# A change to a kernel

A Trainium2 kernel in Tile. Each change is traced through the code before it is run; then its result is given, and at the end why.

## The inputs

From the reference program:

~~~python
D_MODEL = 1024
BATCH = 1
SEQ = 512
DEPTH = 1
HGRN_KDIM = 128
HGRN_VDIM = 128
HGRN_HEADS = D_MODEL // HGRN_KDIM
HGRN_WIDTH = HGRN_HEADS * HGRN_KDIM
GLA_CHUNK = 64
SG_CHUNK = 128
SG_GROUP_CH = 128
SG_GROUPS = D_MODEL // SG_GROUP_CH
SG_WIDTH = SG_GROUPS * SG_GROUP_CH
IN_SPLITS = (HGRN_WIDTH, HGRN_WIDTH, HGRN_WIDTH, HGRN_WIDTH, HGRN_WIDTH,
             SG_WIDTH, SG_WIDTH, SG_WIDTH, D_MODEL, D_MODEL)
IN_WIDTH = 5 * HGRN_WIDTH + 3 * SG_WIDTH + 2 * D_MODEL
RMS_EPS = 1e-6
LN_EPS = 1e-5
LB_FLOOR = 1e-20
CHUNK = 64
MIX_WIDTH = D_MODEL
POOL_WIDTH = MIX_WIDTH // 2
POOL_WINDOWS = (2, 4, 8, 16)
POOL_GROUP = POOL_WIDTH // len(POOL_WINDOWS)
ATTN_HEADS = 8
HEAD_DIM = (MIX_WIDTH - POOL_WIDTH) // ATTN_HEADS
ATTN_WIDTH = ATTN_HEADS * HEAD_DIM
IDX_HEADS = 8
IDX_DIM = 64
TOPK_MAX = 256
Q_BLOCK = 128
ROPE_THETA = 10000.0
MEM_TOKENS = 256
MEM_HEADS = 4
MEM_HEAD_DIM = 128
MEM_WIDTH = MEM_HEADS * MEM_HEAD_DIM
N_GROUPS = 4
EXPERTS_PER_GROUP = 8
def setup_inputs(seed=0):
    out = dict(first_inputs(seed))
    for name, value in second_inputs(seed + 1).items():
        if name != "x":
            out[name + "_2"] = value
    return out
def setup_inputs(seed=0):
    import zlib
    import numpy as np
    out = dict(_drawn_inputs(seed))
    spreads = {}
    factors = {'ln_b': 3.783,
     'q_norm_2': 5.612,
     'k_norm_2': 4.76,
     'idx_k_norm_2': 3.475,
     'xattn_norm_2': 5.247,
     'mem_norm_2': 4.311,
     'xattn_q_norm_2': 5.267,
     'xattn_k_norm_2': 7.776,
     'router_group_b_2': 19.16,
     'router_expert_b_2': 35.247,
     'ffn_norm_2': 8.0}
    for name, (base, spread) in spreads.items():
        noise = np.random.default_rng([zlib.crc32(name.encode()), seed]).standard_normal(out[name].shape)
        drawn = base * np.exp(spread * noise) if base else spread * noise
        out[name] = __import__('jax').numpy.asarray(drawn.astype(out[name].dtype))
    for name, factor in factors.items():
        out[name] = (out[name] * factor).astype(out[name].dtype)
    return out
~~~

## The kernel

This version passes the check below. Parts that the changes do not touch are left out, as marked.

~~~python
import concourse.bass as bass
import concourse.tile as tile
from concourse import mybir
F32 = mybir.dt.float32
F32R = mybir.dt.float32r
BF = mybir.dt.bfloat16
I32 = mybir.dt.int32
U8 = mybir.dt.uint8
AF = mybir.ActivationFunctionType
OP = mybir.AluOpType
AX = mybir.AxisListType
PSUM = bass.MemoryType.PSUM
DRAM = bass.MemoryType.DRAM
S = 512
D = 1024
NEG = -3.0e38
GONE = -3.3e38
NOTOK = 1024.0
def host_consts():
    import numpy as np
    c = {}
    p = np.arange(128)
# ... lines 23 to 42 left out
def ap_of(t, off, dims):
    return bass.AP(tensor=t.tensor, offset=t.offset + off, ap=[t.ap[0]] + [list(d) for d in dims])
def body(tc, I, out, dbg=None, upto=99):
    with tc.tile_pool(name="sb", bufs=1) as sb, tc.tile_pool(name="ps", bufs=2, space=PSUM) as ps, \
            tc.tile_pool(name="dr", bufs=1, space=DRAM) as dr:
        program(tc, I, out, sb, ps, dr, dbg, upto)
def program(tc, I, out, sb, ps, dr, dbg, upto):
    nc = tc.nc
    def dump(name, ap):
        if dbg is not None and name in dbg:
            nc.sync.dma_start(dbg[name], ap)
    def c1(shape, name, dt=F32):
        return sb.tile(shape, dt, name=name)
    def a16(name, dt=F32, shape=(128, 8, 512)):
        return sb.tile(list(shape), dt, name=name, tag="a16", bufs=6)
    def w2(name, shape=(128, 512), dt=F32, bufs=4):
        return sb.tile(list(shape), dt, name=name, tag="s2", bufs=bufs)
    def s4(name, shape=(128, 2, 512), dt=F32):
        return sb.tile(list(shape), dt, name=name, tag="s4", bufs=8)
    def row_bc(ap1, n, name, tag="s4", bufs=8, q=None):
        t = sb.tile([128, n], F32, name=name, tag=tag, bufs=bufs)
        (q or nc.scalar).dma_start(t, bass.AP(tensor=ap1.tensor, offset=ap1.offset, ap=[[0, 128], [1, n]]))
        return t
    def col(ap1, k, name, tag=None, q=None):
        t = sb.tile([128, k], F32, name=name, tag=tag or name, bufs=6 if tag else 1)
        (q or nc.scalar).dma_start(t, bass.AP(tensor=ap1.tensor, offset=ap1.offset, ap=[[1, 128], [128, k]]))
        return t
    mhalf = c1([128, 32], "mhalf")
# ... lines 71 to 74 left out
    def load_x(i):
        xt = s4(f"x{i}", (128, D))
        nc.sync.dma_start(xt, I["x"][0, i * 128:(i + 1) * 128, :])
        xts.append(xt)
    for i in range(2):
        load_x(i)
        if i == 0:
            nw = row_bc(I["norm_w"], D, "nw", q=nc.sync)
            csq = c1([128, 3, 128], "csq")
            nc.sync.dma_start(csq, I["c_sq"])
    ident, adm, iota = csq[:, 0, :], csq[:, 1, :], csq[:, 2, :]
    pend = []
    def flush(keep=0):
        while len(pend) > keep:
            pend.pop(0)()
    def rstd_of(ss, n, k, eps, name):
        r = sb.tile([128, k], F32, name=name, tag="rstd", bufs=6)
        nc.gpsimd.tensor_scalar(r, ss, 1.0 / n, eps, OP.mult, OP.add)
        nc.gpsimd.tensor_tensor(r, r, mhalf[:, :k], OP.pow)
        return r
    def split(src, hi, lo, gain=None, eng=None):
        if gain is None:
            nc.scalar.activation(hi, src, AF.Copy)
            (eng or nc.vector).tensor_tensor(lo, src, hi.bitcast(F32), OP.subtract)
        else:
            nc.scalar.activation(hi, src, AF.Copy, scale=gain)
            nc.vector.scalar_tensor_tensor(lo, src, gain, hi.bitcast(F32), OP.mult, OP.subtract)
    def load_w(src, c0, n, name, kb=8, dst=None, eng=None):
        ncol = src.shape[1]
        if dst is None:
            w = sb.tile([128, 2, kb, n], F32R, name=name, tag="w16", bufs=2)
            dst = (w[:, 0], w[:, 1])
        hi, lo = dst
        k2 = kb // 2
        for b in range(2):
            raw = sb.tile([128, k2, n], F32, name=f"{name}_r{b}", tag="wr", bufs=2)
            nc.sync.dma_start(raw, bass.AP(tensor=src.tensor, offset=src.offset + c0 + b * k2 * 128 * ncol,
                                           ap=[[ncol, 128], [128 * ncol, k2], [1, n]]))
            split(raw, hi[:, b * k2:(b + 1) * k2], lo[:, b * k2:(b + 1) * k2], eng=eng)
        return hi, lo
    def mm3(o, ah, al, bh, bl, first=True, last=True):
        nc.tensor.matmul(o, ah, bh, start=first, stop=False)
        nc.tensor.matmul(o, ah, bl, start=False, stop=False)
        nc.tensor.matmul(o, al, bh, start=False, stop=last)
    def pmm(name):
        return ps.tile([128, 512], F32, name=name, tag="mm", bufs=3)
    def psm(name):
        return ps.tile([128, 512], F32, name=name, tag="sm", bufs=3)
    def ptp(name):
        return ps.tile([128, 512], F32, name=name, tag="tp", bufs=2)
    def proj_T(o, w, c0, act, kb=8, m=128):
        for k in range(kb):
            mm3(o, w[0][:, k, c0:c0 + m], w[1][:, k, c0:c0 + m], act[0][:, k, :], act[1][:, k, :],
                k == 0, k == kb - 1)
    def proj_tok(o, act, i, w, c0, n, ks, kw=None, first=True, last=True):
        kw = ks if kw is None else kw
        for j, (k, k2) in enumerate(zip(ks, kw)):
            mm3(o, act[0][:, k, i * 128:(i + 1) * 128], act[1][:, k, i * 128:(i + 1) * 128],
                w[0][:, k2, c0:c0 + n], w[1][:, k2, c0:c0 + n],
                first and j == 0, last and j == len(ks) - 1)
    def to_T(src, i, dst, nk=8):
        for k0 in range(0, nk, 4):
            p = ptp(f"tp_{dst[0].tensor.name}_{i}_{k0}")
            for k in range(4):
                nc.tensor.transpose(p[:, k * 128:(k + 1) * 128], src[:, (k0 + k) * 128:(k0 + k + 1) * 128], ident)
            pv = p.rearrange("p (k t) -> p k t", k=4)
            split(pv, dst[0][:, k0:k0 + 4, i * 128:(i + 1) * 128], dst[1][:, k0:k0 + 4, i * 128:(i + 1) * 128])
    def sumsq(src, name):
        scr = w2(name + "_s", (128, D), BF)
        ss = sb.tile([128, 1], F32, name=name + "_q", tag="ss", bufs=4)
        nc.scalar.activation(scr, src, AF.Square, accum_out=ss)
        return ss
    def norm_tile(dst, src, wb, name, eps=1e-6):
        r = rstd_of(sumsq(src, name), D, 1, eps, name + "_r")
        nc.vector.scalar_tensor_tensor(dst, src, r, wb, OP.mult, OP.mult)
    def e8(name, shape, dt=F32):
        return sb.tile(list(shape), dt, name=name, tag="e8", bufs=3)
# ... lines 152 to 176 left out
    cmask = sb.tile([128, 6, 64], U8, name="cmask", tag="cm", bufs=1)
# ... lines 178 to 181 left out
    V = a16("V", F32, (128, 4, 1024))
    y = V
    st = {}
    def gla_proj(h):
        hp, j = divmod(h, 2)
        c0 = h * 128
        if j == 0:
# ... lines 189 to 198 left out
            for jj in range(2):
                G = a16(f"G{h + jj}", F32, (128, 8, 512))
                T = e8(f"T{h + jj}", (128, 2048))
# ... lines 202 to 215 left out
            for jj in range(2):
# ... lines 217 to 221 left out
                nc.vector.scalar_tensor_tensor(q, p, float(128 ** -0.5), s, OP.mult, OP.mult)
    def gla_gate(hp):
        wg = load_w(w_in, 4 * D + hp * 256, 256, f"wga{hp}")
        gate = s4(f"gate{hp}", (128, 4, 256))
        for ip in range(2):
            p = pmm(f"pg{hp}_{ip}")
            for ii in range(2):
                proj_tok(p[:, ii * 256:(ii + 1) * 256], hT, 2 * ip + ii, wg, 0, 256, range(8))
            gv = gate[:, 2 * ip:2 * ip + 2, :]
            pv = p.rearrange("p (i c) -> p i c", i=2)
            nc.scalar.activation(gv, pv, AF.Sigmoid)
            nc.vector.tensor_tensor(gv, gv, pv, OP.mult)
        st["gate", hp] = gate
    def gla_scores(h):
# ... lines 236 to 249 left out
        def blocks(kt, qt, name, other=0):
            p = psm(name)
            for c in range(4):
                for j in range(2):
                    k0, q0 = c * 128 + j * 64, c * 128 + (j ^ other) * 64
                    nc.tensor.matmul(p[64 * j:64 * j + 64, c * 64:c * 64 + 64], kt[:, k0:k0 + 64], qt[:, q0:q0 + 64],
                                     start=True, stop=True)
            return p[:, 0:256].rearrange("p (c t) -> p c t", c=4)
        def put(src, other, copy):
            for j in range(2):
                js = slice(64 * j, 64 * j + 64)
                copy(ap_of(G[js], 2048 + (j ^ other) * 64, [[128, 4], [1, 64]]), src[js])
# ... lines 262 to 264 left out
        B = w2(f"B{h}", (128, 4, 64))
        nc.scalar.activation(B, pl, AF.Copy)
        def widen(m):
            nb = 256 // m
            a, sa = toff[m]
            nc.vector.tensor_tensor(
                ap_of(G, 0, [[512, 2], [2 * m, nb], [1, m]]), ap_of(G, 0, [[512, 2], [2 * m, nb], [1, m]]),
                ap_of(T, a + 1, [[sa, 2], [2, nb], [0, m]]), OP.mult)
            nc.vector.tensor_tensor(
                ap_of(G, 1024 + m, [[512, 2], [2 * m, nb], [1, m]]),
                ap_of(G, 1024 + m, [[512, 2], [2 * m, nb], [1, m]]),
                ap_of(T, a + sa, [[-sa, 2], [2, nb], [0, m]]), OP.mult)
# ... lines 277 to 313 left out
    def gla_out(h):
        G, T, q = st[h]
        hp, j = divmod(h, 2)
        sm = st["sm", h]
        gate = st["gate", hp]
        po = psm(f"po{h}")
# ... lines 320 to 328 left out
        ss = sb.tile([128, 4], F32, name=f"oss{h}", tag="ss4", bufs=2)
# ... lines 330 to 336 left out
    def sg_input():
# ... lines 338 to 349 left out
        for i in range(4):
            bst = sb.tile([128, 2, 6], F32, name=f"bst{i}", tag="bst", bufs=2)
# ... lines 352 to 390 left out
    wsT = sb.tile([128, 8, 128], F32, name="wsT", tag="s4", bufs=8)
# ... lines 392 to 420 left out
    yd = dr.tile([2 * S, D], F32, name="yd")
# ... lines 422 to 424 left out
    SC = float(128 ** -0.5)
# ... lines 426 to 431 left out
        pend.append(lambda i=i, xt=xt: to_T(xt, i, (mmT[:, 0], mmT[:, 1])))
# ... lines 433 to 436 left out
    ctok = sb.tile([128, 4], F32, name="ctok", tag="rstd", bufs=6)
    nc.scalar.dma_start(ctok, I["c_tok"])
    rbf = sb.tile([128, 3, 128], BF, name="rbf", tag="cm", bufs=1)
# ... lines 440 to 448 left out
    vm = kvm[:, 1].rearrange("p (i c) -> p i c", i=2)
    def head_norm(p, name, nh, hd):
        t = s4(name)
        nc.scalar.activation(t[:, 0, :], p, AF.Square)
        ss = sb.tile([128, nh], F32, name=name + "_q", tag="ss8", bufs=4)
        nc.vector.tensor_reduce(ss, t[:, 0, :].rearrange("p (h v) -> p h v", h=nh), AX.X, OP.add)
        r = rstd_of(ss, hd, nh, 1e-6, name + "_r")
        nc.vector.tensor_tensor(t[:, 1, :].rearrange("p (h v) -> p h v", h=nh),
                                p.rearrange("p (h v) -> p h v", h=nh), ap_of(r, 0, [[1, nh], [0, hd]]), OP.mult)
        return t
# ... lines 459 to 468 left out
        def turn():
            tp = ptp(f"tkm{c}")
            for h in range(2):
                for i in range(2):
                    nc.tensor.transpose(tp[:, h * 256 + i * 128:h * 256 + i * 128 + 128],
                                        kn[:, i * 256 + h * 128:i * 256 + h * 128 + 128], ident)
            nc.scalar.activation(kmT[:, 2 * c:2 * c + 2, :], tp.rearrange("p (h m) -> p h m", h=2), AF.Copy,
                                 scale=gq[:, 0:1])
# ... lines 477 to 498 left out
    def load_w4(src, name, eng=None):
        ws = [load_w(src, c * 256, 256, f"{name}{c}", eng=eng) for c in range(2)]
        hi, lo = a16(name + "_H", F32R), a16(name + "_L", F32R)
        for c in range(2):
            ws.append(load_w(src, 512 + c * 256, 256, f"{name}{2 + c}",
                             dst=(hi[:, :, c * 256:(c + 1) * 256], lo[:, :, c * 256:(c + 1) * 256]), eng=eng))
        return ws
    def residual(i, c, n, p, xt):
        nc.vector.tensor_tensor(xt[:, c * n:(c + 1) * n], p, xt[:, c * n:(c + 1) * n], OP.add)
    x1d = dr.tile([S, D], F32, name="x1d")
    x2d = dr.tile([S, D], F32, name="x2d")
# ... lines 510 to 518 left out
        def normed(ii):
            i = 2 * ip + ii
            norm_tile(xt[ii], xt[ii], fw, f"nf_{i}")
            nc.sync.dma_start(x1d[i * 128:(i + 1) * 128, :], xt[ii])
            norm_tile(xt[ii], xt[ii], nw, f"n2_{i}")
            pend.append(lambda i=i, x=xt[ii]: to_T(x, i, h2T))
# ... lines 525 to 550 left out
    def rope_gain(ap1, name, t):
        g = row_bc(ap1, 64, name + "_g", tag="s2", bufs=4)
        nc.vector.tensor_tensor(t[:, 0], rope[:, 0], ap_of(g, 0, [[0, 4], [1, 64]]), OP.mult)
        nc.vector.tensor_tensor(t[:, 1, :, 0:32], rope[:, 1, :, 0:32], ap_of(g, 32, [[0, 4], [1, 32]]), OP.mult)
        nc.vector.tensor_tensor(t[:, 1, :, 32:64], rope[:, 1, :, 32:64], ap_of(g, 0, [[0, 4], [1, 32]]), OP.mult)
# ... lines 556 to 578 left out
    sc1 = sb.tile([128, 256], F32, name="sc1", tag="sc1", bufs=1)
    scs = [None, sc1, ksc[:, 1024:1408], ksc[:, 1408:1920]]
    def load_qk(off, c, name):
        return load_w(w_in2, off + c * 256, 256, f"w{name}{c}")
    def qk_unit(w, c, ip, name, tab, norm, put):
        p = pmm(f"p{name}{c}_{ip}")
        for ii in range(2):
            proj_tok(p[:, ii * 256:(ii + 1) * 256], h2T, 2 * ip + ii, w, 0, 256, range(8))
        if norm:
            x = head_norm(p, f"{name}n{c}_{ip}", 8, 64)
        else:
            x = s4(f"{name}x{c}_{ip}")
            nc.scalar.activation(x[:, 1, :], p, AF.Copy)
        ro = rotate(x, tab, 2 * ip, 2, 4, f"{name}o{c}_{ip}", None)
        def turn():
            tp = ptp(f"t{name}{c}_{ip}")
            for pp in range(2):
                for ii in range(2):
                    nc.tensor.transpose(tp[:, pp * 256 + ii * 128:pp * 256 + ii * 128 + 128],
                                        ro[:, ii * 256 + pp * 128:ii * 256 + pp * 128 + 128], ident)
            put(tp.rearrange("p (a t) -> p a t", a=2), c, ip)
        pend.append(turn)
    def put_qi(tp, c, ip):
        nc.scalar.activation(qiT[:, 2 * c:2 * c + 2, ip * 256:(ip + 1) * 256], tp, AF.Copy)
    def put_k(tp, c, ip):
        nc.scalar.activation(kT[:, 2 * c:2 * c + 2, ip * 256:(ip + 1) * 256], tp, AF.Copy)
    def put_q(tp, c, ip):
        nc.scalar.activation(qT[:, 2 * c:2 * c + 2, ip * 256:(ip + 1) * 256], tp, AF.Copy)
# ... lines 607 to 609 left out
    turns = pend[2:]
# ... lines 611 to 631 left out
    kss = sb.tile([128, 4], F32, name="kss", tag="ss8", bufs=4)
# ... lines 633 to 637 left out
    def turn_kz():
        tp = ptp("tkz")
        for i in range(4):
            nc.tensor.transpose(tp[:, i * 128:(i + 1) * 128], kz[:, i].rearrange("p a c -> p (a c)"), ident)
        nc.scalar.activation(kiT, tp, AF.Copy)
    pend.append(turn_kz)
    bias = [adm] + [None] * 3
    def score(i):
        n = 128 * (i + 1)
        acc = scs[i]
        for h in range(8):
            p = psm(f"ps{i}_{h}")
            hs = slice(64 * (h % 2), 64 * (h % 2) + 64)
            nc.tensor.matmul(p[:, :n], qiT[hs, h // 2, i * 128:(i + 1) * 128], kiT[hs, :n], start=True, stop=True)
            rl = w2(f"rl{i}_{h}")
            nc.scalar.activation(rl[:, :n], p[:, :n], AF.Relu)
            if h == 0:
                nc.vector.tensor_scalar(acc, rl[:, :n], wi[:, i, 0:1], 0.0, OP.mult, OP.add)
            else:
                nc.vector.scalar_tensor_tensor(acc, rl[:, :n], wi[:, i, h:h + 1], acc, OP.mult, OP.add)
        nc.vector.tensor_tensor(acc[:, n - 128:n], acc[:, n - 128:n], adm, OP.add)
        bias[i] = acc
    def topk(i):
        acc = bias[i]
        for rd in range(16):
            m8 = sb.tile([128, 8], F32, name=f"m8_{i}_{rd}", tag="m8", bufs=6)
            nc.vector.max(m8, acc)
            nc.vector.match_replace(acc, m8, acc, NEG)
        nc.vector.tensor_scalar(acc, acc, NEG, -1e30, OP.is_gt, OP.mult)
    wk = load_qk(1024, 0, "k")
    qk_unit(wk, 0, 0, "k", rk, True, put_k)
    flush(1)
    score(1)
    qk_unit(wk, 0, 1, "k", rk, True, put_k)
    flush(1)
    score(2)
    wk = load_qk(1024, 1, "k")
    for ip in range(2):
        qk_unit(wk, 1, ip, "k", rk, True, put_k)
        flush(1)
    score(3)
    pcat = a16("pcat", F32R, (128, 2, 4, 512))
    cnt = c1([128, 4, 16], "cnt")
    nc.sync.dma_start(cnt, bass.AP(tensor=I["c_cnt"].tensor, offset=0, ap=[[0, 128], [16, 4], [1, 16]]))
    psc = col(I["pool_scale_2"], 4, "psc", q=nc.sync)
    pw = w2("pw", (128, 4, 128))
    nc.scalar.dma_start(pw, I["pool_w_2"][0].rearrange("g c d -> c g d"))
    pool_in = []
    def pool_unit(c):
        w = load_w(w_in2, c * 256, 256, f"wpu{c}", eng=nc.gpsimd)
        for j in range(2):
            g = 2 * c + j
            p = pmm(f"ppu{g}")
            proj_T(p, w, j * 128, h2T)
            ub = s4(f"pool{g}")
            cs, mx, win = ub[:, 0, :], ub[:, 1, :], 2 << g
            u = w2(f"poolu{g}")
            nc.scalar.activation(u, p, AF.Copy)
            nc.vector.tensor_tensor_scan(cs, u, u, 0.0, OP.add, OP.bypass)
            nc.gpsimd.tensor_tensor(mx[:, win:], cs[:, win:], cs[:, :512 - win], OP.subtract)
            nc.gpsimd.tensor_tensor(mx[:, :win], cs[:, :win], cnt[:, g, :win], OP.mult)
            nc.gpsimd.tensor_tensor(mx[:, :win], mx[:, :win], u[:, :win], OP.subtract)
            nc.vector.scalar_tensor_tensor(mx[:, win:], mx[:, win:], 1.0 / win, u[:, win:], OP.mult, OP.subtract)
            pool_in.append(mx)
            yield
    def pool_out(g):
        pp_ = psm(f"ppm{g}")
        nc.tensor.matmul(pp_, pw[:, g, :], pool_in[g], start=True, stop=True)
        split(pp_, pcat[:, 0, g, :], pcat[:, 1, g, :], psc[:, g:g + 1])
# ... lines 707 to 712 left out
    def v_unit(c, ip):
        p = pmm(f"pvv{c}_{ip}")
        for ii in range(2):
            proj_tok(p[:, ii * 256:(ii + 1) * 256], h2T, 2 * ip + ii, wv2[c], 0, 256, range(8))
        nc.scalar.activation(v[:, 2 * ip:2 * ip + 2, c * 256:(c + 1) * 256],
                             p.rearrange("p (i c) -> p i c", i=2), AF.Copy)
# ... lines 719 to 723 left out
    acat = a16("acat", F32R, (128, 2, 4, 512))
    def attend(i):
        n = 128 * (i + 1)
        po = []
        for pr in range(4):
            pm_ = s4(f"pm{i}_{pr}")
            mx = sb.tile([128, 8], F32, name=f"mx{i}_{pr}", tag="mx8", bufs=6)
            for hh in range(2):
                h = 2 * pr + hh
                p = psm(f"pS{i}_{h}")
                hs = slice(64 * hh, 64 * hh + 64)
                nc.tensor.matmul(p[:, :n], qT[hs, pr, i * 128:(i + 1) * 128], kT[hs, pr, :n], start=True, stop=True)
                nc.vector.tensor_tensor_reduce(out=pm_[:, hh, :n], in0=p[:, :n], in1=bias[i][:, :n], scale=1.0,
                                               scalar=NEG, op0=OP.add, op1=OP.max, accum_out=mx[:, hh:hh + 1])
            nc.scalar.activation(mx[:, 2:4], mx[:, 0:2], AF.Copy, scale=-0.125)
            for hh in range(2):
                nc.scalar.activation(pm_[:, hh, :n], pm_[:, hh, :n], AF.Exp, bias=mx[:, 2 + hh:3 + hh], scale=0.125,
                                     accum_out=mx[:, 4 + hh:5 + hh])
            nc.vector.reciprocal(mx[:, 6:8], mx[:, 4:6])
            for hh in range(2):
                nc.scalar.activation(pm_[:, hh, :n], pm_[:, hh, :n], AF.Copy, scale=mx[:, 6 + hh:7 + hh])
            def gather(pr=pr, pm_=pm_):
                if pr == 0:
                    po.append(pmm(f"pat{i}"))
                pt = s4(f"PT{i}_{pr}")
                for hh in range(2):
                    tp = ptp(f"tP{i}_{pr}_{hh}")
                    for j in range(i + 1):
                        nc.tensor.transpose(tp[:, j * 128:(j + 1) * 128], pm_[:, hh, j * 128:(j + 1) * 128], ident)
                    if hh:
                        nc.scalar.activation(pt[:, hh, :n], tp[:, :n], AF.Copy)
                    else:
                        nc.vector.tensor_copy(pt[:, hh, :n], tp[:, :n])
                for j in range(i + 1):
                    for hh in range(2):
                        h = 2 * pr + hh
                        nc.tensor.matmul(po[0][64 * hh:64 * hh + 64, pr * 128:(pr + 1) * 128],
                                         v[:, j, h * 64:(h + 1) * 64], pt[:, hh, j * 128:(j + 1) * 128],
                                         start=j == 0, stop=j == i)
                if pr == 3:
                    split(po[0].rearrange("p (a t) -> p a t", a=4), acat[:, 0, :, i * 128:(i + 1) * 128],
                          acat[:, 1, :, i * 128:(i + 1) * 128])
            pend.append(gather)
            yield
    def fill_first():
        for c in range(2):
            v_unit(c, 1)
            yield
        for c in range(2):
            yield from pool_unit(c)
            if c == 0:
                topk(3)
        for g in range(4):
            pool_out(g)
        yield
    fill = fill_first()
    for i in range(2):
        for _ in attend(i):
            next(fill, None)
            flush(2)
        if i == 0:
            topk(2)
    for _ in fill:
        pass
    wrt = w2("wrt", (128, 8, 40))
    nc.gpsimd.memset(wrt[:, :, 4:8], 0.0)
# ... lines 790 to 802 left out
    def mix_out(ip):
        xt = [s4(f"xs{2 * ip + ii}", (128, D)) for ii in range(2)]
        for ii in range(2):
            i = 2 * ip + ii
            nc.sync.dma_start(xt[ii], x1d[i * 128:(i + 1) * 128, :])
        def part(p, i, c):
            proj_tok(p, (pcat[:, 0], pcat[:, 1]), i, wo2[c], 0, 256, range(4), last=False)
            proj_tok(p, (acat[:, 0], acat[:, 1]), i, wo2[c], 0, 256, range(4), range(4, 8), first=False)
        def normed(ii):
            i = 2 * ip + ii
            nc.sync.dma_start(x2d[i * 128:(i + 1) * 128, :], xt[ii])
            h = s4(f"h3_{i}", (128, D))
            norm_tile(h, xt[ii], nwx, f"n3_{i}")
            turns.append(lambda i=i, x=h: to_T(x, i, h3T))
        if ip == 0:
            for c in range(4):
                p = pmm(f"pwo2{c}_{ip}")
                for ii in range(2):
                    part(p[:, ii * 256:(ii + 1) * 256], 2 * ip + ii, c)
                for ii in range(2):
                    residual(2 * ip + ii, c, 256, p[:, ii * 256:(ii + 1) * 256], xt[ii])
                yield
            for ii in range(2):
                normed(ii)
        else:
            for ii in range(2):
                for c2 in range(2):
                    p = pmm(f"pwo2{c2}_{ip}_{ii}")
                    for c in range(2):
                        part(p[:, c * 256:(c + 1) * 256], 2 * ip + ii, 2 * c2 + c)
                    residual(2 * ip + ii, c2, 512, p, xt[ii])
                    yield
                normed(ii)
    turns = []
    fill = mix_out(0)
    for i in range(2, 4):
        for k, _ in enumerate(attend(i)):
            flush(2)
            if k % 2 or i == 3:
                next(fill, None)
    flush()
    for _ in fill:
        pass
    h3T = (a16("h3T_h", F32R), a16("h3T_l", F32R))
    for _ in mix_out(1):
        pass
    for f in turns[:2]:
        f()
    pend.extend(turns[2:])
    if dbg is not None and "x2" in dbg:
        nc.sync.dma_start(dbg["x2"], x2d.rearrange("(i p) d -> p i d", p=128))
    if upto <= 2:
        return
# ... lines 856 to 858 left out
    def load_gu(e, name, tag="a16", steps=False):
        gu = sb.tile([128, 2, 8, 256], F32, name=f"gu{name}", tag=tag, bufs=6 if tag == "a16" else 2)
        if name in ("0", "1"):
            fetch = [lambda c=c, w=w: nc.sync.dma_start(gu[:, c], w[e].rearrange("(k p) f -> p k f", p=128))
                     for c, w in enumerate((wge, wue))]
        else:
            fetch = [lambda c=c, w=w: nc.sync.dma_start(gu[:, c].rearrange("p k f -> p (k f)"),
                                                        w[e].rearrange("(p k) f -> p (k f)", p=128))
                     for c, w in enumerate((wge, wue))]
        if steps:
            return gu, fetch
        for f in fetch:
            f()
        return gu
    def load_dn(es, name, tag, steps=False):
        if tag == "wr":
            dn = [sb.tile([128, D], F32, name=f"dn{name}_{f}", tag="wr", bufs=2) for f in range(2)]
# ... lines 876 to 878 left out
        else:
            t = sb.tile([128, len(es), 2, D], F32, name=f"dn{name}", tag=tag, bufs=3 if tag == "e8" else 2)
# ... lines 881 to 889 left out
    PLACES = ((("a16", "a16"), ("e8", "e8")), (("a16", "a16"), ("w16",)), (("a16", "w16"), ("e8", "wr")))
    gus = [load_gu(e, str(e)) for e in range(4)]
    qm = e8("qm", (128, 4, 512))
    wxq = [load_w(I["xattn_wq_2"][0], c * 256, 256, f"wxq{c}") for c in range(2)]
    def xq_unit(c, ip):
        p = pmm(f"pxq{c}_{ip}")
        for ii in range(2):
            proj_tok(p[:, ii * 256:(ii + 1) * 256], h3T, 2 * ip + ii, wxq[c], 0, 256, range(8))
        qn = head_norm(p, f"xqn{c}_{ip}", 4, 128)[:, 1, :]
        def turn():
            tp = ptp(f"txq{c}_{ip}")
            for h in range(2):
                for ii in range(2):
                    nc.tensor.transpose(tp[:, h * 256 + ii * 128:h * 256 + ii * 128 + 128],
                                        qn[:, ii * 256 + h * 128:ii * 256 + h * 128 + 128], ident)
            nc.scalar.activation(qm[:, 2 * c:2 * c + 2, ip * 256:(ip + 1) * 256],
                                 tp.rearrange("p (a t) -> p a t", a=2), AF.Copy)
        pend.append(turn)
    for c in range(2):
        xq_unit(c, 0)
    turns = pend[2:]
    del pend[2:]
    flush()
    pend.extend(turns)
    for c in range(2):
        xq_unit(c, 1)
        flush(2)
    wxo = [load_w(I["xattn_wo_2"][0], c * 512, 512, f"wxo{c}", kb=4) for c in range(2)]
    fx = a16("fx", F32, (128, 4, D))
    nc.sync.dma_start(fx, x2d.rearrange("(i p) d -> p i d", p=128))
    gus.append(load_gu(4, "4"))
    oT = {}
    def xatt(i):
        po = []
        for hp in range(2):
            p = psm(f"pxs{i}_{hp}")
            for hh in range(2):
                h = 2 * hp + hh
                nc.tensor.matmul(p[:, hh * 256:(hh + 1) * 256], qm[:, h, i * 128:(i + 1) * 128], kmT[:, h, :],
                                 start=True, stop=True)
            mx = sb.tile([128, 8], F32, name=f"xmx{i}_{hp}", tag="mx8", bufs=6)
            nc.vector.tensor_reduce(mx[:, 0:2], p.rearrange("p (h m) -> p h m", h=2), AX.X, OP.max)
            nc.vector.tensor_scalar(mx[:, 2:4], mx[:, 0:2], -1.0, None, OP.mult)
            pept = s4(f"xpe{i}_{hp}")
            pe, pt = pept[:, 0, :], pept[:, 1, :]
            for hh in range(2):
                nc.scalar.activation(pe[:, hh * 256:(hh + 1) * 256], p[:, hh * 256:(hh + 1) * 256], AF.Exp,
                                     bias=mx[:, 2 + hh:3 + hh], accum_out=mx[:, 4 + hh:5 + hh])
            nc.vector.reciprocal(mx[:, 6:8], mx[:, 4:6])
            for hh in range(2):
                nc.vector.tensor_scalar(pe[:, hh * 256:(hh + 1) * 256], pe[:, hh * 256:(hh + 1) * 256],
                                        mx[:, 6 + hh:7 + hh], None, OP.mult)
            def gather(hp=hp, pe=pe, pt=pt):
                if hp == 0:
                    po.append(pmm(f"pxo{i}"))
                tp = ptp(f"txp{i}_{hp}")
                for a in range(4):
                    nc.tensor.transpose(tp[:, a * 128:(a + 1) * 128], pe[:, a * 128:(a + 1) * 128], ident)
                nc.vector.tensor_copy(pt, tp)
                for hh in range(2):
                    h = 2 * hp + hh
                    for a in range(2):
                        nc.tensor.matmul(po[0][:, h * 128:(h + 1) * 128], vm[:, a, h * 128:(h + 1) * 128],
                                         pt[:, hh * 256 + a * 128:hh * 256 + a * 128 + 128],
                                         start=a == 0, stop=a == 1)
                if hp == 1:
                    o2 = s4(f"oT{i}", (128, 2, 4, 128), F32R)
                    oT[i] = (o2[:, 0], o2[:, 1])
                    split(po[0].rearrange("p (a t) -> p a t", a=4), o2[:, 0], o2[:, 1])
            pend.append(gather)
            yield
    CAP = 64
    x3d = dr.tile([S, D], F32, name="x3d")
    rs = c1([128, 4], "rs")
    rb = e8("rb", (128, 2048))
    rbo = [0]
    def carve(*shape):
        n = 1
        for x in shape:
            n *= x
        o, rbo[0] = rbo[0], rbo[0] + n
        assert rbo[0] <= 2048
        dims, step = [], n
        for x in shape:
            step //= x
            dims.append([step, x])
        return ap_of(rb, o, dims)
    lg = carve(4, 40)
    def cross_out(i):
        xt = fx[:, i, :]
        scr = w2(f"n4_{i}_s", (128, 512), BF)
        ss = sb.tile([128, 2], F32, name=f"n4_{i}_q", tag="ss", bufs=4)
        for c in range(2):
            p = pmm(f"pwx{c}_{i}")
            for k in range(4):
                mm3(p, oT[i][0][:, k, :], oT[i][1][:, k, :], wxo[c][0][:, k, :], wxo[c][1][:, k, :], k == 0, k == 3)
            residual(i, c, 512, p, xt)
            nc.scalar.activation(scr, xt[:, c * 512:(c + 1) * 512], AF.Square, accum_out=ss[:, c:c + 1])
        nc.gpsimd.tensor_tensor(ss[:, 0:1], ss[:, 0:1], ss[:, 1:2], OP.add)
        r = rs[:, i:i + 1]
        nc.gpsimd.tensor_scalar(r, ss[:, 0:1], 1.0 / D, 1e-6, OP.mult, OP.add)
        nc.gpsimd.tensor_tensor(r, r, mhalf[:, :1], OP.pow)
        nc.sync.dma_start(x3d[i * 128:(i + 1) * 128, :], xt)
        def logits():
            xT = s4(f"x3T{i}", (128, 8, 128))
            for k0 in range(0, 8, 4):
                p = ptp(f"tph4_{i}_{k0}")
                for k in range(4):
                    nc.tensor.transpose(p[:, k * 128:(k + 1) * 128], ap_of(xt, k0 + k, [[8, 128]]), ident)
                pv = p.rearrange("p (k t) -> p k t", k=4)
                if k0:
                    nc.scalar.activation(xT[:, 4:8, :], pv, AF.Copy)
                else:
                    nc.vector.tensor_copy(xT[:, 0:4, :], pv)
            p = psm(f"prt{i}")
            for k in range(8):
                nc.tensor.matmul(p[:, :40], xT[:, k, :], wrt[:, k, :], start=k == 0, stop=k == 7)
            nc.vector.scalar_tensor_tensor(lg[:, i, :], p[:, :40], r, brb, OP.mult, OP.add)
        return logits
    V_ = nc.vector
    R2 = sb.tile([128, 2, 4, 2, 32], F32, name="R2", tag="sc1", bufs=1)
# ... lines 1011 to 1014 left out
    def route(i):
        def top(src, k, b, name):
            m8 = sb.tile([128, 8], F32, name=f"{name}8_{i}", tag="m8", bufs=6)
            V_.max(m8, src)
            V_.tensor_copy(best[:, i, b, 0:k], m8[:, 0:k])
            rest = carve(src.shape[-1])
            V_.match_replace(rest, best[:, i, b, :], src, GONE)
            return rest
# ... lines 1023 to 1056 left out
    def count(i):
        for i2 in range(i + 1):
            nc.tensor.matmul(cnts[:, i * 32:(i + 1) * 32], trib if i2 == i else oneb, mh[:, i2, :],
                             start=i2 == 0, stop=i2 == i)
        vv = carve(2)
        V_.scalar_tensor_tensor(vv, cnts[:, i * 32:i * 32 + 2], 1.0, mh[:, i, 0:2], OP.add, OP.mult)
        V_.tensor_tensor(sel[:, i], ap_of(iota, 1, [[0, 2], [1, 64]]), ap_of(vv, 0, [[1, 2], [0, 64]]), OP.is_equal)
    def place(i):
        Cn = carve(2, 32)
        V_.tensor_tensor(Cn, ohs[:, :, i, :], ap_of(cnts, i * 32, [[0, 2], [1, 32]]), OP.mult)
        V_.tensor_reduce(pos[:, i, :], Cn, AX.X, OP.add)
        V_.tensor_tensor(am[:, i], ap_of(iota, 0, [[0, 2], [1, 64]]), ap_of(pos, i * 2, [[1, 2], [0, 64]]), OP.is_equal)
    def lists_of(p, i, src):
        for j in range(2):
            for par in range(2):
                nc.tensor.matmul(p[64 * par:64 * par + 64, 0:16], am[:, i, j, :],
                                 ap_of(src[:, j, i, :], par, [[2, 16]]),
                                 start=j == 0 and i == 0, stop=j == 1 and i == 3)
    for i in range(4):
        for _ in xatt(i):
            flush(3)
        if i > 1:
            pend.append(cross_out(i - 2))
    flush()
    pend.append(cross_out(2))
    flush()
    lgs = cross_out(3)
    for i in range(3):
# ... lines 1085 to 1088 left out
    lgs()
    if dbg is not None and "x3" in dbg:
        nc.sync.dma_start(dbg["x3"], fx)
    if upto <= 3:
        return
    gates = route(3)
    rows0 = [pmm(f"rows0_{half}") for half in range(2)]
    def rows_of(i):
        for k in range(8):
            nc.tensor.matmul(rows0[k // 4][:, (k % 4) * 128:(k % 4 + 1) * 128], fx[:, i, k * 128:(k + 1) * 128],
                             sel[:, i].rearrange("p e s -> p (e s)"), start=i == 0 and k % 4 == 0,
                             stop=i == 3 and k % 4 == 3)
# ... lines 1101 to 1111 left out
    def tokens(p, n, name):
        src = sb.tile([128, n], I32, name=name + "_i", tag=name[:2] + "_i")
        V_.tensor_scalar(src, p, NOTOK, None, OP.add)
        e = sb.tile([128, n], F32, name=name + "_e", tag=name[:2] + "_e")
        V_.tensor_scalar(e, p, NOTOK, None, OP.add)
        return src, e
    def places(p, n):
        row, rowf = c1([128, n], "row", I32), c1([128, n], "rowf")
        V_.tensor_scalar(row, p, NOTOK, None, OP.add)
        V_.tensor_scalar(rowf, p, NOTOK, None, OP.add)
        src, e = c1([128, n], "srci", I32), c1([128, n], "srcf")
        V_.tensor_scalar(e, rowf, float(S), -float(S), OP.is_ge, OP.mult)
        V_.tensor_tensor(e, e, rowf, OP.add)
        V_.tensor_copy(src, e)
        return row, src, e
# ... lines 1127 to 1129 left out
    def fetch_rows(h, sidx):
        nc.gpsimd.indirect_dma_start(out=h, out_offset=None, in_=x3d,
                                     in_offset=bass.IndirectOffsetOnAxis(ap=sidx, axis=0),
                                     bounds_check=S - 1, oob_is_err=False)
    def turn_rows(h, name):
        for k0 in range(0, 8, 4):
            tp = ptp(f"thg{name}_{k0}")
            for k in range(4):
                nc.tensor.transpose(tp[:, k * 128:(k + 1) * 128], ap_of(h, k0 + k, [[8, 128]]), ident)
            yield tp
    def expert_up(rows, r, gate, ws, name, between=None):
        m = 128 // len(ws)
        hT_ = s4(f"hgT{name}", (128, 8, 128))
        for k0, tp in zip((0, 4), rows):
            V_.tensor_tensor(hT_[:, k0:k0 + 4, :], tp.rearrange("p (k t) -> p k t", k=4),
                             ap_of(fcol0 if name == "0" else fcol, k0, [[1, 4], [0, 128]]), OP.mult)
        pg = pmm(f"pgu{name}")
        for k in range(8):
            if between and k == 2:
                between()
            for a, (gu, _) in enumerate(ws):
                nc.tensor.matmul(pg[m * a:m * a + m, :], hT_[:, k, m * a:m * a + m],
                                 ap_of(gu, k * 256, [[2048, 2], [1, 256]]), start=k == 0, stop=k == 7)
        sh = w2(f"sh{name}")
        sa = sh[:, 0:256]
        nc.scalar.activation(sa, pg[:, 0:256], AF.Silu, scale=r)
        V_.scalar_tensor_tensor(sa, sa, gate, pg[:, 256:512], OP.mult, OP.mult)
        return sh
    def expert_down(sh, ws, src, name, last=False, row=None):
        m = 128 // len(ws)
        sa, hd = sh[:, 0:256], sh[:, 256:512].rearrange("p (f t) -> p f t", f=2)
        tp = ptp(f"thd{name}")
        for f in range(2):
            nc.tensor.transpose(tp[:, f * 128:(f + 1) * 128], ap_of(sa, f, [[2, 128]]), ident)
        nc.scalar.activation(hd, tp[:, :256].rearrange("p (f t) -> p f t", f=2), AF.Copy)
        if row is not None:
            yr = s4(f"yr{name}", (128, D))
            for half in range(2):
                hs = slice(half * 512, half * 512 + 512)
                po = psm(f"pdn{name}_{half}")
                for f in range(2):
                    for a, (gu, dn) in enumerate(ws):
                        nc.tensor.matmul(po[m * a:m * a + m, :], hd[:, f, m * a:m * a + m], dn[f][:, hs],
                                         start=f == 0, stop=f == 1)
                if half:
                    V_.tensor_copy(yr[:, hs], po)
                else:
                    nc.scalar.activation(yr[:, hs], po, AF.Copy)
            nc.gpsimd.indirect_dma_start(out=yd, out_offset=bass.IndirectOffsetOnAxis(ap=row, axis=0), in_=yr,
                                         in_offset=None, bounds_check=2 * S - 1, oob_is_err=False)
            return None
        yh, yl = s4(f"yh{name}", (128, D), F32R), s4(f"yl{name}", (128, D), F32R)
        put = []
        def down(half):
            hs = slice(half * 512, half * 512 + 512)
            po = psm(f"pdn{name}_{half}")
            for f in range(2):
                for a, (gu, dn) in enumerate(ws):
                    nc.tensor.matmul(po[m * a:m * a + m, :], hd[:, f, m * a:m * a + m], dn[f][:, hs],
                                     start=f == 0, stop=f == 1)
            split(po, yh[:, hs], yl[:, hs])
        def where():
            put.append(w2(f"put{name}", dt=F32R))
            for i in range(4):
                V_.tensor_scalar(put[0][:, i * 128:(i + 1) * 128], iota, float(128 * i), src, OP.add, OP.is_equal)
        def add(i, half):
            p = (pmm if half else psm)(f"pad{name}_{i}_{half}")
            hs = slice(half * 512, half * 512 + 512)
            pi = put[0][:, i * 128:(i + 1) * 128]
            nc.tensor.matmul(p, pi, yh[:, hs], start=True, stop=False)
            nc.tensor.matmul(p, pi, yl[:, hs], start=False, stop=True)
            V_.tensor_tensor(fx[:, i, hs], fx[:, i, hs], p, OP.add)
        def add_rows():
            where()
            for i in range(4):
                for half in range(2):
                    add(i, half)
        if last:
            where()
            for half in range(2):
                down(half)
            results()
            for half in range(2):
                hs = slice(half * 512, half * 512 + 512)
                for i in range(4):
                    add(i, half)
                    nc.sync.dma_start(out[0, i * 128:(i + 1) * 128, hs], fx[:, i, hs])
            return None
        for half in range(2):
            down(half)
        return add_rows
    row, srci, srcf = places(plist[:, 0:16], 16)
    def results():
        ys = [sb.tile([128, 4, D], F32, name=f"yt{j}", tag=tag, bufs=n)
              for j, (tag, n) in enumerate((("w16", 2), ("a16", 6)))]
        for i in range(4):
            for j in range(2):
                t = ys[j][:, i, :]
                nc.sync.dma_start(t, yd[j * S + i * 128:j * S + (i + 1) * 128, :])
            nc.gpsimd.tensor_tensor(ys[0][:, i, :], ys[0][:, i, :], ys[1][:, i, :], OP.add)
        for i in range(4):
            V_.tensor_tensor(fx[:, i, :], fx[:, i, :], ys[0][:, i, :], OP.add)
    for r in range(1, 4):
        fetch_rows(hg[r % 3], srci[:, r:r + 1])
# ... lines 1234 to 1236 left out
    def other_lists():
        for c in range(2):
            p = psm(f"pgl{c}")
            for i in range(4):
                lists_of(p, i, R2[:, :, :, c, :])
            V_.tensor_copy(grs[:, c, :], p[:, 0:16])
        pall = psm("pall")
        for i in range(4):
            nc.tensor.matmul(pall[:, 0:32], oneb, mh[:, i, :], start=i == 0, stop=i == 3)
        V_.tensor_reduce(nmx, pall[:, 0:32], AX.X, OP.max)
        V_.tensor_copy(nmi, nmx)
    add_rows = None
    ONEHOT = (2, 5, 8, 11, 14, 15)
    for r in range(16):
        es, (gtags, dtags), last = (2 * r, 2 * r + 1), PLACES[r % 3], r == 15
        gu, fetch = [], []
        for e, tag in zip(es, gtags):
            if e < len(gus):
                gu.append(gus[e])
            else:
                t, f = load_gu(e, str(e), tag, True)
                gu.append(t)
                fetch += f
        dn = []
        for x, tag in enumerate(dtags):
            d, f = load_dn(es if len(dtags) == 1 else es[x:x + 1], f"{r}_{x}", tag, True)
            dn += d
            fetch += f
        for f in fetch:
            f()
        ws = list(zip(gu, dn))
        rows = turn_rows(hg[r % 3], f"{r}") if r else rows0
        sh = expert_up(rows, grs[:, 1, r:r + 1], grs[:, 0, r:r + 1], ws, f"{r}",
                       None if r else other_lists)
        if r and r + 3 < 16:
            fetch_rows(hg[r % 3], srci[:, r + 3:r + 4])
        if add_rows:
            add_rows()
        add_rows = expert_down(sh, ws, srcf[:, r:r + 1], f"{r}", last, None if r in ONEHOT else row[:, r:r + 1])
    nval = nc.values_load(nmi[0:1, 0:1], min_val=0, max_val=S)
    ecnt = c1([128, 1], "ecnt")
    nc.vector.memset(ecnt, 0.0)
    posx = c1([128, 4, 2], "posx")
    with tc.If(nval > CAP):
        with tc.For_i(0, 32, 1) as e:
            ws = [(load_gu(e, "x"), load_dn([e], "x", "w16")[0])]
            ov = w2("ov")
            sel, t, ams = ov[:, 0:32], ov[:, 32:160].rearrange("p (i e) -> p i e", i=4), ov[:, 160:288]
# ... lines 1285 to 1287 left out
            for j in range(2):
                rx = sb.tile([128, 4, 3], F32, name=f"rx{j}v", tag=f"rx{j}")
# ... lines 1290 to 1294 left out
            for rr in range(4):
# ... lines 1296 to 1303 left out
                gx_ = sb.tile([128, 2], F32, name=f"lx{rr}_g", tag="lx_g")
# ... lines 1305 to 1310 left out
def kernel(**inputs):
# ... lines 1312 to 1318 left out
    arrays, I = {}, {}
    for name, a in host.items():
        a = np.ascontiguousarray(a)
        arrays["in_" + name] = a
        I[name] = nc.dram_tensor("in_" + name, a.shape, mybir.dt.from_np(a.dtype), kind="ExternalInput").ap()
    out = nc.dram_tensor("out", (1, S, D), F32, kind="ExternalOutput").ap()
# ... lines 1325 to 1329 left out
~~~

## The check

Each version is built for the chip and then run in the instruction-level simulator with its race detector on. The run must end, and the outputs must be finite and agree with the reference within bounds. A version can fail by a data race, a semaphore race, a deadlock, NaN or inf, wrong values, a read of memory that it has not written, or a refusal by the build. The simulator fills memory that was never written with NaN and refuses most reads of bytes that still belong to an earlier tile. Tile gives a tile its slot at its first write; tiles of one tag take their slots in the order in which the code first writes them, while other ready work may be reordered; a deadlock over slots is found when the kernel is built.

## Change 1, to the kernel above

~~~diff
--- before.py
+++ after.py
@@ -84,6 +84,11 @@
             nc.sync.dma_start(csq, I["c_sq"])
     ident, adm, iota = csq[:, 0, :], csq[:, 1, :], csq[:, 2, :]
     pend = []
+    def behind(step):
+        seconds.add(step)
+        at = next((j + 1 for j, f in enumerate(pend) if f not in seconds), len(pend))
+        pend.insert(at, step)
+    seconds = set()
     def flush(keep=0):
         while len(pend) > keep:
             pend.pop(0)()
@@ -669,7 +674,7 @@
     flush(1)
     score(1)
     qk_unit(wk, 0, 1, "k", rk, True, put_k)
-    flush(1)
+    flush(2)
     score(2)
     wk = load_qk(1024, 1, "k")
     for ip in range(2):
@@ -754,15 +759,17 @@
                         nc.scalar.activation(pt[:, hh, :n], tp[:, :n], AF.Copy)
                     else:
                         nc.vector.tensor_copy(pt[:, hh, :n], tp[:, :n])
-                for j in range(i + 1):
-                    for hh in range(2):
-                        h = 2 * pr + hh
-                        nc.tensor.matmul(po[0][64 * hh:64 * hh + 64, pr * 128:(pr + 1) * 128],
-                                         v[:, j, h * 64:(h + 1) * 64], pt[:, hh, j * 128:(j + 1) * 128],
-                                         start=j == 0, stop=j == i)
-                if pr == 3:
-                    split(po[0].rearrange("p (a t) -> p a t", a=4), acat[:, 0, :, i * 128:(i + 1) * 128],
-                          acat[:, 1, :, i * 128:(i + 1) * 128])
+                def values():
+                    for j in range(i + 1):
+                        for hh in range(2):
+                            h = 2 * pr + hh
+                            nc.tensor.matmul(po[0][64 * hh:64 * hh + 64, pr * 128:(pr + 1) * 128],
+                                             v[:, j, h * 64:(h + 1) * 64], pt[:, hh, j * 128:(j + 1) * 128],
+                                             start=j == 0, stop=j == i)
+                    if pr == 3:
+                        split(po[0].rearrange("p (a t) -> p a t", a=4), acat[:, 0, :, i * 128:(i + 1) * 128],
+                              acat[:, 1, :, i * 128:(i + 1) * 128])
+                behind(values)
             pend.append(gather)
             yield
     def fill_first():
@@ -770,17 +777,19 @@
             v_unit(c, 1)
             yield
         for c in range(2):
-            yield from pool_unit(c)
+            for j, _ in enumerate(pool_unit(c)):
+                if c or j:
+                    pool_out(2 * c + j - 1)
+                yield
             if c == 0:
                 topk(3)
-        for g in range(4):
-            pool_out(g)
+        pool_out(3)
         yield
     fill = fill_first()
     for i in range(2):
         for _ in attend(i):
             next(fill, None)
-            flush(2)
+            flush(3)
         if i == 0:
             topk(2)
     for _ in fill:
@@ -837,7 +846,7 @@
     fill = mix_out(0)
     for i in range(2, 4):
         for k, _ in enumerate(attend(i)):
-            flush(2)
+            flush(3)
             if k % 2 or i == 3:
                 next(fill, None)
     flush()
@@ -905,19 +914,6 @@
             nc.scalar.activation(qm[:, 2 * c:2 * c + 2, ip * 256:(ip + 1) * 256],
                                  tp.rearrange("p (a t) -> p a t", a=2), AF.Copy)
         pend.append(turn)
-    for c in range(2):
-        xq_unit(c, 0)
-    turns = pend[2:]
-    del pend[2:]
-    flush()
-    pend.extend(turns)
-    for c in range(2):
-        xq_unit(c, 1)
-        flush(2)
-    wxo = [load_w(I["xattn_wo_2"][0], c * 512, 512, f"wxo{c}", kb=4) for c in range(2)]
-    fx = a16("fx", F32, (128, 4, D))
-    nc.sync.dma_start(fx, x2d.rearrange("(i p) d -> p i d", p=128))
-    gus.append(load_gu(4, "4"))
     oT = {}
     def xatt(i):
         po = []
@@ -946,18 +942,35 @@
                 for a in range(4):
                     nc.tensor.transpose(tp[:, a * 128:(a + 1) * 128], pe[:, a * 128:(a + 1) * 128], ident)
                 nc.vector.tensor_copy(pt, tp)
-                for hh in range(2):
-                    h = 2 * hp + hh
-                    for a in range(2):
-                        nc.tensor.matmul(po[0][:, h * 128:(h + 1) * 128], vm[:, a, h * 128:(h + 1) * 128],
-                                         pt[:, hh * 256 + a * 128:hh * 256 + a * 128 + 128],
-                                         start=a == 0, stop=a == 1)
-                if hp == 1:
-                    o2 = s4(f"oT{i}", (128, 2, 4, 128), F32R)
-                    oT[i] = (o2[:, 0], o2[:, 1])
-                    split(po[0].rearrange("p (a t) -> p a t", a=4), o2[:, 0], o2[:, 1])
+                def values():
+                    for hh in range(2):
+                        h = 2 * hp + hh
+                        for a in range(2):
+                            nc.tensor.matmul(po[0][:, h * 128:(h + 1) * 128], vm[:, a, h * 128:(h + 1) * 128],
+                                             pt[:, hh * 256 + a * 128:hh * 256 + a * 128 + 128],
+                                             start=a == 0, stop=a == 1)
+                    if hp == 1:
+                        o2 = s4(f"oT{i}", (128, 2, 4, 128), F32R)
+                        oT[i] = (o2[:, 0], o2[:, 1])
+                        split(po[0].rearrange("p (a t) -> p a t", a=4), o2[:, 0], o2[:, 1])
+                behind(values)
             pend.append(gather)
             yield
+    for c in range(2):
+        xq_unit(c, 0)
+    turns = pend[2:]
+    del pend[2:]
+    flush()
+    pend.extend(turns)
+    first = xatt(0)
+    for c in range(2):
+        xq_unit(c, 1)
+        flush(2)
+        next(first)
+    wxo = [load_w(I["xattn_wo_2"][0], c * 512, 512, f"wxo{c}", kb=4) for c in range(2)]
+    fx = a16("fx", F32, (128, 4, D))
+    nc.sync.dma_start(fx, x2d.rearrange("(i p) d -> p i d", p=128))
+    gus.append(load_gu(4, "4"))
     CAP = 64
     x3d = dr.tile([S, D], F32, name="x3d")
     rs = c1([128, 4], "rs")
@@ -1073,8 +1086,10 @@
                                  ap_of(src[:, j, i, :], par, [[2, 16]]),
                                  start=j == 0 and i == 0, stop=j == 1 and i == 3)
     for i in range(4):
-        for _ in xatt(i):
-            flush(3)
+        for _ in (xatt(i) if i else first):
+            flush(4)
+        if not i:
+            flush(4)
         if i > 1:
             pend.append(cross_out(i - 2))
     flush()
@@ -1155,7 +1170,7 @@
         nc.scalar.activation(sa, pg[:, 0:256], AF.Silu, scale=r)
         V_.scalar_tensor_tensor(sa, sa, gate, pg[:, 256:512], OP.mult, OP.mult)
         return sh
-    def expert_down(sh, ws, src, name, last=False, row=None):
+    def expert_down(sh, ws, src, name, last=False, row=None, hold=False, held=None):
         m = 128 // len(ws)
         sa, hd = sh[:, 0:256], sh[:, 256:512].rearrange("p (f t) -> p f t", f=2)
         tp = ptp(f"thd{name}")
@@ -1192,12 +1207,15 @@
             put.append(w2(f"put{name}", dt=F32R))
             for i in range(4):
                 V_.tensor_scalar(put[0][:, i * 128:(i + 1) * 128], iota, float(128 * i), src, OP.add, OP.is_equal)
+        def terms(i, half):
+            hs = slice(half * 512, half * 512 + 512)
+            return [(put[0][:, i * 128:(i + 1) * 128], t[:, hs]) for t in (yh, yl)]
         def add(i, half):
             p = (pmm if half else psm)(f"pad{name}_{i}_{half}")
             hs = slice(half * 512, half * 512 + 512)
-            pi = put[0][:, i * 128:(i + 1) * 128]
-            nc.tensor.matmul(p, pi, yh[:, hs], start=True, stop=False)
-            nc.tensor.matmul(p, pi, yl[:, hs], start=False, stop=True)
+            ts = (held(i, half) if held else []) + terms(i, half)
+            for x, (a, b) in enumerate(ts):
+                nc.tensor.matmul(p, a, b, start=x == 0, stop=x == len(ts) - 1)
             V_.tensor_tensor(fx[:, i, hs], fx[:, i, hs], p, OP.add)
         def add_rows():
             where()
@@ -1217,6 +1235,9 @@
             return None
         for half in range(2):
             down(half)
+        if hold:
+            where()
+            return terms
         return add_rows
     row, srci, srcf = places(plist[:, 0:16], 16)
     def results():
@@ -1270,9 +1291,10 @@
                        None if r else other_lists)
         if r and r + 3 < 16:
             fetch_rows(hg[r % 3], srci[:, r + 3:r + 4])
-        if add_rows:
+        if add_rows and not last:
             add_rows()
-        add_rows = expert_down(sh, ws, srcf[:, r:r + 1], f"{r}", last, None if r in ONEHOT else row[:, r:r + 1])
+        add_rows = expert_down(sh, ws, srcf[:, r:r + 1], f"{r}", last, None if r in ONEHOT else row[:, r:r + 1],
+                               r == 14, add_rows if last else None)
     nval = nc.values_load(nmi[0:1, 0:1], min_val=0, max_val=S)
     ecnt = c1([128, 1], "ecnt")
     nc.vector.memset(ecnt, 0.0)
~~~

### Trace

1. Hunks in order.
   - `behind` and `seconds`: host-side ordering of `pend`; no buffer.
   - `flush(1)` becomes `flush(2)` before `score(2)`: one k turn is held longer.
   - `attend`: the value matmuls and the `acat` split become `values`, queued later; `pt` (tag `s4`, 8 slots) and `po` (tag `mm`, 3 banks).
   - `fill_first`: `pool_out` is spread among the pool units; `pcat` (tag `a16`, 6 slots), tag `sm`.
   - Two `flush(2)` become `flush(3)`.
   - `xatt` is split the same way, and `xatt(0)` starts inside the xq loop; `qm`, `oT`, `pept` (`s4`).
   - `expert_down`: r=14 returns `terms`, and r=15 adds four matmuls into one bank; `put14`, `yh14`, `yl14` live longer.

2. Do the closures see the right variables? `values` in `attend` reads `pt` and `pr` (locals of its own `gather` call), `i` and `po` (of its own `attend` frame), and has its own `j`, `hh`, `h`. In `xatt` it reads `hp` and `pt` from the defaults `def gather(hp=hp, pe=pe, pt=pt)`. No late binding reaches a later trip. `seconds` keeps the functions alive, so membership cannot be confused by a reused object. `del pend[2:]` and `pend.extend` keep the same list.

3. `attend` queue from an empty list with `flush(3)`. Trips 1 to 3 give [g0,g1,g2]. Trip 4: g0 runs and leaves [g1,v0,g2,g3]; length 4, so g1 runs and leaves [v0,g2,v1,g3]; v0 runs, leaving [g2,v1,g3]. Trip 5: g2 runs, giving [v1,g3,v2,g4]; v1 runs. So each later trip does one gather and one values, and v0..v3 stay in order. The last `flush()` runs all: with only seconds left, `at` falls to `len(pend)`. `po.append` in g0 precedes v0, and the split stands in v3 after its matmuls.

4. Does `po` lose its accumulation? Each group has `start=j == 0` and finishes inside one `values`. The hh halves are in different quadrants, and the Trainium skill's PSUM page says that `first_mm` clears bits over bank × quadrants, not data. Completed columns keep their data. One `po` is open at a time, since v3 of one i precedes v0 of the next; `mm` has 3 slots.

5. Could turns left over from the q units now come too late for `qT`? The lines before `attend` are left out. With two left over, [a,b], a runs in trip 2's flush, before pr=2, and b in trip 3's, before attend(1). If these are c=1's turns, pr=2 of i=0 is the first reader of `qT[:, 2, 0:128]` and a has run. The printed lines do not show otherwise, so the point stays partly open.

6. `s4` in the first attends. Trip 4 peak: pm0–pm3, ub0, ub1 = 6; `pool_out(0)` frees ub0; pt0 and pt1 keep it at 6; v0 frees pt0. Trip 5: pm2,3,4, pt1, ub1, ub2 = 6. Formerly four `ub` lived to the end, so the earlier pool outputs pay for `pt`. In attends 2–3: three pm, two pt, two `xs` = 7, or two `h3_` in place of `xs` = 7. A long-lived row such as `nwx` (unseen tag) could make 8 of 8. Even beyond that, `values` depends only on a written `pt`, `v` and `po`, so it can run and free its slot without the waiting gather.

7. `pool_out` indices: units c=0 j=1, c=1 j=0, c=1 j=1 call 0, 1, 2, then 3 at the end. `pool_in` has been appended through g=2c+j before each yield, so index g−1 exists. Yields number 2+4+1 = 7, as before.

8. `pcat` is now first written at the fourth `next`, before `acat` and before `h2T`'s last reads at the sixth; formerly `acat` came first, both after those reads. Can `a16` block? Other live `a16` tiles are in left-out lines. If `pcat` must wait, what frees `h2T` is the g2 and g3 projections, which need `mm` banks (`po`, ppu2, ppu3: three), weights, `u` and `ub`, none of them held behind `pcat`. Held `sm` banks of pp_ do not stand in front of those projections. No cycle follows from the printed lines.

9. `flush(2)` before `score(2)`: pend is [k00,k01], so neither runs; `score` reads `qiT` and `kiT`, and `turn_kz` already ran in the first `flush(1)`. The next `flush(1)`, after unit (1,0), runs both. `kT` is first read in `attend`, later. One more `ro` is live; `rotate` is left out, so its tag is not known. Its turn needs nothing from the later unit.

10. `first` against `qm`. pend = [xq00,xq10] after the flush. c=0: xq01 is appended, `flush(2)` runs xq00, which writes `qm[:, 0:2, 0:256]`; hp=0 of i=0 reads heads 0–1, columns 0–127: written. pend [xq10,xq01,g0]. c=1: xq11 is appended; xq10 and xq01 run; hp=1 reads heads 2–3: written. pend [g0,xq11,g1]. The `for` over `first` then ends with no trip.

11. i=1: [g0,xq11,g1,g2], nothing; then g3: g0 runs, v0 goes behind xq11, xq11 runs, leaving [v0,g1,g2,g3]. So `qm[:, 2:4, 256:512]` precedes i=2. i=2 hp0: v0 runs. hp1: g1, g2 and v1 run, leaving [g3,v2,g4,g5]. `cross_out(0)` is called now and reads `oT[0]`, set by v1 (hp=1 of i=0) just before. That is the narrowest place, and it holds.

12. i=3 hp0, from [g3,v2,g4,g5,L0,g6]: g3, v2, g4, v3 run; v3 sets `oT[1]`. hp1: g5, v4. `cross_out(1)` finds `oT[1]`. The full `flush()` runs L0, v5 (`oT[2]`), g6, g7, v6, L1, v7 (`oT[3]`), ahead of `cross_out(2)` and `cross_out(3)`. Live `s4`: at most five `pept` plus `oT` or an xqn, under 8. `mx` is not read by `gather`, so 6 slots of `mx8` are no tighter.

13. r=14 and 15. Both are in `ONEHOT`, so row is None. r=14 runs `where()` and returns `terms`; r=13 had returned None. At r=15 `add_rows and not last` skips, and `held=add_rows` passes it. `add` issues four matmuls: start at x=0, stop at x=3, one bank, one accumulating group, all F32R pairs as before. `put` is a list per call, so `put14` and `put15` differ. `s2`: put14, sh15, put15 = 3 of 4. `s4`: yh14, yl14, hgT15, yh15, yl15 = 5; with three `hg` tiles, if they share the tag, 8. Both products are added once; the fp32 sum order changes only rounding.

14. Weighing: no printed line shows a read before its write, and no new tile or operand kind appears. The riskiest new access is `cross_out(0)` reading `oT[0]`, closed by v1 running in the preceding `flush(4)`. What remains is slot pressure in `s4` and `a16` and the leftover q turns, which depend on left-out lines. The forecast is a pass.

Verdict before the run: it passes the check (chance of passing: 79 in 100).

### Result

The version read memory that it had not written, or went out of bounds.

~~~text
RuntimeError: Attempt to read data for sbuf tensor acat_7586 (id: 581) accessed memory that's potentially conflicting with
  - mT_l_5708 (line 57, 
~~~

## Trying a fix

The message, cut after "line 57, ", reports a read of `acat_7586` (id 581) in bytes still belonging to `mT_l_5708`; line 57, the return in `a16`, goes with `mT_l`. Numbering pieces across attends, attend(1) ends with `[g6,v5,g7]`. Attend(2) leaves `[g7,v6,g8]` after k=0 and `[g8,v7,g9]` after k=1, where `next(fill, None)` starts `mix_out(0)`. Its `part` reads `acat` columns 0:256, but v7, whose split writes 128:256, is still queued. Previously g7 held that split and ran in time. Deferring it to `values` with `flush(3)` set the fault off. A repair must run v7 before that first `next`. Lowering only that flush keeps the other holds and the fill positions. The `xatt` queue has no such slip: v1, v3, v5 and v7 precede their `cross_out` calls.

~~~diff
--- before.py
+++ after.py
@@ -847,5 +847,5 @@
     for i in range(2, 4):
         for k, _ in enumerate(attend(i)):
-            flush(3)
+            flush(2 if (i, k) == (2, 1) else 3)
             if k % 2 or i == 3:
                 next(fill, None)
~~~

At i=2, k=1 the queue `[g7,v6,g8,g9]` now runs g7, v6, g8, v7 and leaves `[g9,v8]`, so both 128-column halves that `mix_out(0)` reads are written. Afterwards `pm9`, `pt8` and two `xs` take four `s4` slots; the next gather raises that to seven, the earlier peak. `po` for i=2 is first written in v8, after v7. The remaining risk is a later fault that this stop hid, or slots held by left-out lines. Chance of passing: 87 in 100.

The patched version passed the check.

The pass confirms that v7 in time suffices. A deadlock over slots or a q turn that came too late would have failed this run, but the pass shows neither the exact slot counts nor how many q turns were left over. The queue count also takes it that the left-out lines 790 to 802 do not touch `pend`; both runs fit that. The patched version was not run on a chip. The patch cures the fault: `acat` is written before `mix_out(0)` reads it. It gives up the hold on g8 and v7, which run one trip sooner; after k=2 the queue is again as in the failing version. By the same count `flush(2)` throughout that loop would also do, but it would give up the longer hold on every trip of the loop; it was not run.

## Why change 1 failed

Tile orders accesses as the code issues them, so a read issued before its write gets no wait for it: the write becomes the later access, and the reader takes what the slot held before. In the passing kernel `flush(2)` ran the gather with its `split` before that `next`. A chip would meet the fault too (not run): by the code's order, stale bytes enter `residual`, then `x2d`.

The trace in hindsight. Step 3 had the queue right: "each later trip does one gather and one values". No step carried it to the consumer, `next(fill, None)` in the loop over `range(2, 4)`. Step 1 listed "Two `flush(2)` become `flush(3)`", and that second loop was examined only for `s4` slots in step 6. Five more trips from the state that step 3 reaches after trip 5 lead to the first `proj_tok` on `acat`.

Step 14's "no printed line shows a read before its write" is therefore false, and its riskiest access, `oT[0]`, was the wrong one: the check made there in steps 11 and 12 holds on recount, but `acat` was not given it.

To carry over. When a deferred step's write is moved later in its queue, by a split or by a longer hold, run the queue by hand to the first reader of that write, including generators advanced from the same loop, and confirm that the write has been issued.
